# A change to a kernel

A Trainium2 kernel in raw Bass. Each change is traced through the code before it is run; then its result is given, and at the end why.

## The inputs

From the reference program:

~~~python
D_MODEL = 1024
BATCH = 1
SEQ = 256
DEPTH = 2
N_META = 16
N_MIXERS = 2
N_A_LAYERS = (DEPTH + 1) // 2
N_B_LAYERS = DEPTH // 2
DA_HEADS = 8
DA_HEAD_DIM = D_MODEL // (2 * DA_HEADS)
DA_V_DIM = 2 * DA_HEAD_DIM
Q_BLOCK = 128
SUBLN_EPS = 1e-5
RW_HEAD_DIM = 64
RW_HEADS = D_MODEL // RW_HEAD_DIM
RW_DECAY_LORA = 64
RW_AAA_LORA = 64
RW_GATE_LORA = 160
RW_N_MIX = 6
RW_LNX_EPS = 64e-5
D_FF = 2816
N_EXPERTS = 8
TOP_K = 2
D_FF_EXPERT = 3584
LN_EPS = 1e-5
DEEPNORM_ALPHA = (2.0 * DEPTH) ** 0.25
DEEPNORM_BETA = (8.0 * DEPTH) ** -0.25
N_EVEN = (DEPTH + 1) // 2
N_ODD = DEPTH // 2
MLA_HEADS = 8
MLA_Q_RANK = 384
MLA_KV_RANK = 256
MLA_NOPE = 64
MLA_ROPE = 32
MLA_V = 64
MLA_QK = MLA_NOPE + MLA_ROPE
RET_HEADS = 8
RET_DK = 64
RET_DV = 64
RET_CHUNK = 128
RET_DECAY_BASE = 5.0
GLA_HEADS = 4
GLA_DK = 128
GLA_DV = 256
GLA_GATE_RANK = 16
GLA_TAU = 16.0
GLA_CHUNK = 64
CONV_W = 3
ROPE_THETA = 10000.0
EPS = 1e-6
EVEN_OUT = MLA_HEADS * MLA_V + RET_HEADS * RET_DV
def setup_inputs(seed=0):
    out = dict(first_inputs(seed))
    for name, value in second_inputs(seed + 1).items():
        if name != "x":
            out[name + "_2"] = value
    return out
def setup_inputs(seed=0):
    import zlib
    import numpy as np
    out = dict(_drawn_inputs(seed))
    spreads = {}
    factors = {'attn_lam_k2': 5.596,
     'attn_subln_g': 2.674,
     'rw_k_k': 3.286,
     'rw_lnx_g': 3.473,
     'rw_lnx_b': 3.015,
     'mla_q_norm_2': 8.0,
     'mla_kv_norm_2': 8.0,
     'mla_q_head_norm_2': 8.0,
     'mla_k_head_norm_2': 8.0,
     'ret_out_norm_2': 18.808,
     'mix_norm_odd_2': 2.926,
     'gla_b_gate_fwd_2': 3.871,
     'gla_b_gate_bwd_2': 3.927,
     'gla_out_norm_2': 19.209,
     'ffn_conv_b_2': 13.97,
     'ffn_norm_2': 8.0}
    for name, (base, spread) in spreads.items():
        noise = np.random.default_rng([zlib.crc32(name.encode()), seed]).standard_normal(out[name].shape)
        drawn = base * np.exp(spread * noise) if base else spread * noise
        out[name] = __import__('jax').numpy.asarray(drawn.astype(out[name].dtype))
    for name, factor in factors.items():
        out[name] = (out[name] * factor).astype(out[name].dtype)
    return out
~~~

## The kernel

This version passes the check below. Parts that the changes do not touch are left out, as marked.

~~~python
import numpy as np
import concourse.bass as bass
from concourse import mybir
from contextlib import ExitStack, nullcontext
D, T0, T1, C = 1024, 272, 256, 56
FF, FE, NE = 2816, 3584, 8
ALPHA = float(4.0 ** 0.25)
LAM_INIT = 0.8 - 0.6 * float(np.exp(0.0))
BW = 3072
RING = 3
SLOTS = 2
PIECE = 1024
def tiles_of(name, get, nk, cols, wide=0):
    return [(name, get, nk, c0, cw, max(cw, wide)) for c0, cw in cols]
def cuts(n, w, c0=0):
# ... lines 16 to 89 left out
        for (name, get, nk, c0, cw, pw), x in b:
# ... lines 91 to 137 left out
    at, out = 0, {}
    for name, n, _ in items:
# ... lines 140 to 143 left out
    at, n = columns(items)
# ... lines 145 to 149 left out
def consts():
# ... lines 151 to 155 left out
    blk = ((p[:, None] // 64) == (p[None, :] // 64)).astype(f)
    i64, j64 = np.arange(64)[None, :], (p % 64)[:, None]
    c = [("ident", 128, lambda _: np.eye(128, dtype=f)),
         ("o1024", 128, full(1024)), ("o128", 128, full(128)), ("o256", 128, full(256)), ("o384", 128, full(384)),
         ("blk", 128, lambda _: blk), ("blk64", 128, lambda _: blk / f(64)),
         ("gm0", 64, lambda _: (j64 <= i64).astype(f)), ("gm1", 64, lambda _: (j64 > i64).astype(f))]
    for h in (16, 32):
        inv = (f(10000.0) ** (-np.arange(h, dtype=f) / f(h))).astype(f)
        c.append((f"inv{h}", h, lambda _, inv=inv: np.broadcast_to(inv[None], (128, len(inv)))))
    c.append(("centre", 128, lambda _: (np.eye(128) - blk / 64).astype(f)))
    head_of = (np.arange(30)[None, :] - 14 == p[:, None] // 64).astype(f)
    c.append(("heads64", 30, lambda _: head_of / f(64)))
    c.append(("s256", 7, lambda _: np.broadcast_to(((np.arange(7) == 3) / f(256)).astype(f)[None], (128, 7))))
    c.append(("before", 64, lambda _: np.broadcast_to((e8[None, :] < e8[:, None]).astype(f).reshape(1, 64), (128, 64))))
    c.append(("eps", 3, lambda _: np.broadcast_to(np.array([[1e-5, 1e-6, 64e-5]], f), (128, 3))))
    return c
def distances():
# ... lines 173 to 175 left out
        last = np.zeros((128, T0))
# ... lines 177 to 179 left out
    return [("negd", 4 * T0, lambda _: np.concatenate(far, axis=1).astype(f))]
def relatives():
    j2 = np.arange(256).reshape(2, 128).T
    rel = (np.arange(256)[None, None, :] - j2[:, :, None]).astype(np.float32)
    return [("relp", 512, lambda _: np.maximum(rel, 0).reshape(128, -1)),
            ("reln", 512, lambda _: np.maximum(-rel, 0).reshape(128, -1))]
def scan_consts():
    f = np.float32
# ... lines 188 to 194 stand in the diff
        c.append((f"lu{lv}", 64, lambda _, level=level: level(s, t).astype(f)))
        c.append((f"ld{lv}", 64, lambda _, level=level: level(t, s).astype(f)))
    at0 = np.ones(T0, f)
    at0[::C] = 0
    at1 = np.ones(T0, f)
    at1[[0, *range(T0 % C, T0, C)]] = 0
    for n, a in (("begin0", at0), ("begin1", at1)):
        c.append((n, T0, lambda _, a=a: np.broadcast_to(a[None], (128, T0))))
# ... lines 203 to 205 left out
def moe_consts():
    p = np.arange(128)
    f = np.float32
    return [("iota", 128, lambda _: np.broadcast_to(p.astype(f)[None], (128, 128))),
            ("lt", 128, lambda _: (p[:, None] < p[None, :]).astype(f)),
# ... lines 211 to 218 left out
        self.sem, self.n, self.at = sem, 0, {}
    def on(self, *key):
        self.n += 1
        if key:
            assert self.at.setdefault(key, self.n) == self.n, key
        return self.sem, 1
    def mark(self, *key):
        assert self.at.setdefault(key, self.n) == self.n, key
    def now(self):
        return self.sem, self.n
# ... lines 229 to 234 left out
    def wait_ge(self, *events):
        for sem, v in events:
            if v > self.past.get(id(sem), 0):
                self.eng.wait_ge(sem, v)
                self.past[id(sem)] = v
    def way(self):
        return Lane(self.eng, self.past)
class Counting:
# ... lines 243 to 245 left out
    tensor_copy = memset = tensor_reduce = reciprocal = copy_predicated = tensor_tensor_scan = step
# ... lines 247 to 255 left out
        self.at, self.gone = {}, {}
# ... lines 257 to 259 left out
    def take(self, key, n=1):
        b = self.turn
        if b % n or b + n > 8:
            b = -(-b // n) * n % 8
        self.turn = (b + n) % 8
        free = [ev for k in self.held[b:b + n] if k is not None for ev in self.gone.get(k, ())]
        self.held[b:b + n] = [key] * n
        self.at[key] = b
        return b, free
# ... lines 269 to 271 left out
def split_plan(blocks):
    flat = [(t, bi, x) for bi, (b, _) in enumerate(blocks) for t, x in b]
    high, low, slot, before = {}, {}, {}, {}
    at = {"next": 0, "piece": 0, "low": None, "ahead": True}
# ... lines 276 to 323 left out
def build(nc, x_d, ws_d, par_d, con_d, dis_d, scn_d, rel_d, ow_d, moe_d, pos_d, out_d):
# ... lines 325 to 328 left out
    with ctx:
# ... lines 330 to 339 left out
        AB = 8 * T0
        XW = AB + 112
        NL = 2 * SLOTS * BW + 4 * XW
# ... lines 343 to 348 left out
        scan_t = sb("scan_t", [128, NL])
# ... lines 350 to 360 left out
        ps_t = ctx.enter_context(nc.psum_tensor("ps", [128, 8, 512], fp32))
        PS = ps_t[:, :, :]
        def par(n):
            return par_t[:, pc[n][0]:pc[n][0] + pc[n][1]]
        def con(n):
            return con_t[:, cc[n][0]:cc[n][0] + cc[n][1]]
        def cut(t, off, *shape):
            n = int(np.prod(shape))
            assert off + n <= t.shape[1], (off, shape, t.shape)
            v = t[:, off:off + n]
            if len(shape) == 2:
                v = v.rearrange("p (a b) -> p a b", a=shape[0])
            if len(shape) == 3:
                v = v.rearrange("p (a b c) -> p a b c", a=shape[0], b=shape[1])
            return v
# ... lines 376 to 381 left out
        pe, dv, ac, po = (Signal(sem(f"s_{n}_done")) for n in ("pe", "dve", "act", "pool"))
        s_in = {n: sem(f"s_in_{n}") for n in ("x", "par", "con", "pos", "dis", "scn", "rel", "ow", "moe")}
# ... lines 384 to 390 left out
        psum = Banks()
# ... lines 392 to 395 left out
        flat, high_at, low_at, slot_of, slot_before = split_plan(blocks)
        tiles = {}
        for n, (t, _, _) in enumerate(flat):
# ... lines 399 to 498 left out
        def residual_pe(w, e, name, x, T, key, src, fill=None, each=0):
# ... lines 500 to 520 left out
        def layer_norm_dve(w, e, key, src, dst, small, T, x, then=None):
# ... lines 522 to 537 left out
        def layer_norm_act(w, e, key, src, dst, tmp, small, g, bb, x, *free, then=None):
# ... lines 539 to 542 left out
            e.activation(small, PS[:, psum[key, "var"], 0:small.shape[1]], ACT.Sqrt, bias=con("eps")[:, 0:1]).then_inc(*ac.on(key, "root"))
            psum.gone[key, "var"] = [ac.now()]
            for k in range(8):
                w.wait_ge(dv[key, "scaled", k])
                e.activation(dst[:, k, :], src[:, k, :], ACT.Identity, scale=par(g)[:, k:k + 1], bias=par(bb)[:, k:k + 1]).then_inc(*ac.on(key, "out", k))
# ... lines 548 to 590 left out
        X = cut(xt, 0, 8, T0)
# ... lines 592 to 620 left out
        def attention_pe(w, e):
# ... lines 622 to 674 left out
            for h in range(8):
                b, free = psum.take(("sub scale", h))
                w.wait_ge(*free, dv["sub scales"], IN_CON)
                e.matmul(PS[:, b, 0:T0], bc(con("ident")[0:8, h:h + 1], 128), a_small[0:8, :], start=True, stop=True).then_inc(*pe.on("sub scale", h))
# ... lines 679 to 681 left out
        def attention_dve(w, e):
            e.memset(PS, 0.0).then_inc(*dv.on("cleared"))
            for s in range(2):
                for v in (xh, xl):
                    e.memset(f32(v[s][:, AB:XW]), 0.0).then_inc(*dv.on())
# ... lines 687 to 722 left out
            def weigh(u):
                i = u % NB
                S, E, m = a_st[i], a_ex[i], a_sm[i]
# ... lines 726 to 731 left out
                e.scalar_tensor_tensor(out=S, in0=E[:, 1, :], scalar=m[:, 8:9], in1=E[:, 0, :], op0=MUL, op1=ADD).then_inc(*dv.on("weighed", u))
# ... lines 733 to 761 left out
        def attention_act(w, e):
# ... lines 763 to 773 left out
            for h in range(8):
                e.activation(slope[:, h, :], con("ident"), ACT.Copy, scale=-2.0 ** (-1 - h)).then_inc(*ac.on())
# ... lines 776 to 786 left out
            def turned(u):
                x, qi = UNITS[u]
                pt = PS[:, psum["turned", u], 0:384].rearrange("p (k q) -> p k q", k=3)
                dst = aP[x] if qi is None else aT[x % 2][:, :, 128 * qi:128 * qi + 128]
                w.wait_ge(pe["turned", u], *([pe["values", x - 2]] if qi is not None and x > 1 else []))
                e.activation(dst[:, 0:2, :], pt[:, 0:2, :], ACT.Copy).then_inc(*ac.on())
                e.activation(dst[0:16, 2, :], pt[0:16, 2, :], ACT.Copy).then_inc(*ac.on("turned", u))
                psum.gone["turned", u] = [ac.now()]
# ... lines 795 to 863 left out
        def ffn_dve(w, e):
# ... lines 865 to 867 left out
            e.tensor_tensor(own_share, own_share, par("mu10"), SUB).then_inc(*dv.on("own share"))
# ... lines 869 to 891 left out
        Rr, Kr, KK, Vr, Yb = (at(i * AB, 8, T0) for i in range(5))
# ... lines 893 to 896 left out
        CH = [(c0, min(C, T0 - c0)) for c0 in range(0, T0, C)]
# ... lines 898 to 958 left out
        def first_mix_dve(w, e, n):
            if 0 < n < 9:
                k = n - 1
                v, (m0, m1) = XS[:, k % 4, :], (par(f"mu{i}0")[:, k:k + 1] for i in range(2))
                w.wait_ge(ac["own share", k])
# ... lines 964 to 971 left out
        def first_mix_act(w, e, n):
            if n < 8:
                w.wait_ge(ac["ln01", "out", n], dv["own share"], *([dv["low", "mix0", n - 4]] if n > 3 else []))
                e.activation(XS[:, n % 4, :], X[:, n, :], ACT.Identity, scale=own_share[:, n:n + 1]).then_inc(*ac.on("own share", n))
# ... lines 976 to 1012 left out
        def project_act(w, e):
            first_mix_act(w, e, 8)
            w.wait_ge(*bar("ffn"))
            for m, dst in enumerate((Rr, Kr, Vr)):
# ... lines 1017 to 1050 left out
        sc, ns = columns(scan_consts())
        scn = cut(scan_t, 8 * 8 * T0, ns)
        def sn(name):
            return scn[:, sc[name][0]:sc[name][0] + sc[name][1]]
        ka_rest, ka_rest2 = (cut(scan_t, 8 * 8 * T0 + ns + 8 * i, 8) for i in range(2))
        ring_flat = ring[:, :, :].rearrange("p a b -> p (a b)")
# ... lines 1057 to 1062 stand in the diff
                    v = cut(t, o, *shape)
# ... lines 1064 to 1073 stand in the diff
                self.x_level, self.y_level = ("lu", "ld") if n == 0 else ("ld", "lu")
                self.x_side, self.y_side = (1, 0) if n == 0 else (0, 1)
# ... lines 1076 to 1086 stand in the diff
            return slice(64 * (i % 4), 64 * (i % 4) + n)
        def side(v, lv, s):
            m = 2 ** lv
            if len(v.shape) == 2:
                return v.rearrange("q (b s m) -> q b s m", s=2, m=m)[:, :, s, :]
            return v.rearrange("q i (b s m) -> q i b s m", s=2, m=m)[:, :, :, s, :]
        def halves(v, lv):
            return v.rearrange("q (i b m) -> q i b m", i=8, m=2 ** lv)
        def spread(v, lv):
            return v.rearrange("q x (i t) -> q (x i) t", i=4)[:, :, 0:32].rearrange("q i (b m) -> q i b m", m=2 ** lv)
        def level_mask(name, lv, s, n=8):
            m = side(sn(f"{name}{lv}").bitcast(u32), lv, s)
            return m[:, None, :, :].broadcast_to([128, n, 32 // 2 ** lv, 2 ** lv])
        def eights(b, n=64):
            return PS[:, b:b + 2, 0:256].rearrange("q x (i t) -> q x i t", i=4)[:, :, :, 0:n]
        def pairs(v):
            return v.rearrange("q (x i) t -> q x i t", x=2)
        def fours(v, lv):
            return v.rearrange("q x (i b m) -> q x i b m", i=4, m=2 ** lv)
# ... lines 1106 to 1108 left out
        ow = cut(Kr.rearrange("p a t -> p (a t)"), 0, nw)
# ... lines 1110 to 1112 left out
        def streams(steps, bonus, late):
# ... lines 1114 to 1116 left out
                next(runs[0])
            for _ in range(PREPARE + 2):
                for g in runs:
                    next(g)
            runs.append(bonus())
            while runs:
# ... lines 1123 to 1128 stand in the diff
                d = dirs[n]
                for hf in range(2):
                    for name, src in (("w2", HW), ("a2", HA)):
                        for i in range(4):
                            b, free = psum.take((name, n, hf, i))
                            w.wait_ge(*free)
                            c = 128 * (4 * hf + i)
                            e.matmul(PS[:, b, 0:T0], sn(name)[64 * n:64 * n + 64, c:c + 128], src[64 * n:64 * n + 64, :], start=True, stop=True).then_inc(
# ... lines 1137 to 1142 left out
                for ci, c in enumerate(d.order):
                    u = (n, ci)
                    c0, cn = CH[c]
                    cs = slice(c0, c0 + cn)
                    for q in range(2):
                        b, free = psum.take(("G", *u, q), 2)
# ... lines 1149 to 1185 stand in the diff
                        if lv < 5:
# ... lines 1187 to 1211 stand in the diff
                    yield
# ... lines 1213 to 1219 stand in the diff
                        b, free = psum.take(("S", *u), 2)
                        w.wait_ge(*free)
# ... lines 1222 to 1251 stand in the diff
                for k in range(8):
                    for n in range(2):
                        b, free = psum.take(("out a", n, k))
                        w.wait_ge(*free)
                        e.matmul(PS[:, b, 0:T0], sn("a2")[64 * n:64 * n + 64, 128 * k:128 * k + 128], HA[64 * n:64 * n + 64, :], start=True, stop=True).then_inc(
                            *pe.on("out a", n, k))
# ... lines 1258 to 1275 left out
        def scan_act(w, e):
            w.wait_ge(IN_SCN, IN_PAR)
            def steps(n):
                d = dirs[n]
                for hf in range(2):
                    d0 = slice(4 * hf, 4 * hf + 4)
                    t1, t2, cum = d.t1[hf], d.t2[hf], d.AR[:, 0, d0, :]
                    for name, dst, bias in (("w2", t1, f"w0{n}"), ("a2", t2, f"a0{n}")):
# ... lines 1284 to 1288 left out
                        if name == "a2":
                            w.wait_ge(ac.now(), dv["k_a rest"])
                            for i in range(4):
                                k = 4 * hf + i
                                e.activation(d.BK[:, 1, k, :], t2[:, i, :], ACT.Identity, scale=par("k_a")[:, k:k + 1], bias=ka_rest[:, k:k + 1]).then_inc(*ac.on())
# ... lines 1294 to 1296 left out
                    e.activation(d.AR[:, 1, d0, :], cum, ACT.Exp, scale=lam_w).then_inc(*ac.on("decay", n, hf))
# ... lines 1298 to 1302 left out
                def identity(ci):
                    if ci < NC:
                        w.wait_ge(*([pe["N", n, ci - 1]] if ci else [dv["prepared", n, 1]]))
                        for v in (d.X, d.Y):
                            e.activation(v, sn("id2")[:, None, :].broadcast_to([128, 8, 64]), ACT.Copy).then_inc(*ac.on())
                        ac.mark("identity", n, ci)
                identity(0)
                for ci, c in enumerate(d.order):
# ... lines 1311 to 1323 stand in the diff
                        w.wait_ge(pe["T", *u, lv])
                        b = psum["T", *u, lv]
                        e.activation(side(d.T.rearrange("q (x i) t -> q x (i t)", x=2), lv, d.y_side), PS[:, b:b + 2, 0:128].rearrange("q x (i m) -> q x i m", m=2 ** lv), ACT.Copy).then_inc(*ac.on("T", *u, lv))
                        psum.gone["T", *u, lv] = [ac.now()]
                        yield
                        yield
                    w.wait_ge(pe["Z", *u])
                    e.activation(pairs(d.Z), eights(psum["Z", *u]), ACT.Copy).then_inc(*ac.on("Z", *u))
# ... lines 1332 to 1338 stand in the diff
                        identity(ci + 1)
                        yield
                    if y_first(n, c):
                        w.wait_ge(pe["y", *u])
                        e.activation(pairs(Yb[:, :, c0:c0 + cn]), eights(psum["y", *u], cn), ACT.Copy).then_inc(*ac.on("y", c))
                        psum.gone["y", *u] = [ac.now()]
                    yield
            def bonus():
                for k in range(8):
# ... lines 1348 to 1354 left out
                    e.activation(VV[:, k, :], VV[:, k, :], ACT.Identity, scale=par("k_a")[:, k:k + 1], bias=ka_rest2[:, k:k + 1]).then_inc(*ac.on("key of out", k))
# ... lines 1356 to 1367 left out
        def scan_dve(w, e):
# ... lines 1369 to 1372 left out
            def steps(n):
                d = dirs[n]
                for hf in range(2):
                    d0 = slice(4 * hf, 4 * hf + 4)
                    kk, r = KK[:, d0, :], Rr[:, d0, :]
                    t1, t2 = d.t1[hf], d.t2[hf]
                    A, R, B, K = d.AR[:, 0, d0, :], d.AR[:, 1, d0, :], d.BK[:, 0, d0, :], d.BK[:, 1, d0, :]
                    for i in range(4):
# ... lines 1381 to 1384 left out
                        e.tensor_tensor_scan(cum, sn(f"begin{n}"), ld, 0.0, MUL, ADD).then_inc(*dv.on())
# ... lines 1386 to 1395 left out
                    m = (NC - 1) * C
                    if n == 0:
                        e.tensor_copy(d.PC[:, d0, 0:NC - 1], R[:, :, 0:m].rearrange("q i (c t) -> q i c t", t=C)[:, :, :, C - 1]).then_inc(*dv.on())
                        e.tensor_copy(d.PC[:, d0, NC - 1:NC], R[:, :, T0 - 1:T0]).then_inc(*dv.on())
                    else:
                        e.tensor_copy(d.PC[:, d0, 0:NC - 1], R[:, :, 0:m].rearrange("q i (c t) -> q i c t", t=C)[:, :, :, 0]).then_inc(*dv.on())
# ... lines 1402 to 1408 left out
                    e.scalar_tensor_tensor(out=A, in0=kk, scalar=-1.0, in1=t1, op0=MUL, op1=MUL).then_inc(*dv.on("prepared", n, hf))
                    yield
                for ci, c in enumerate(d.order):
                    u = (n, ci)
                    c0, cn = CH[c]
# ... lines 1414 to 1420 stand in the diff
                    w.wait_ge(ac["identity", *u], dv.now(), pe["Ut", *u])
                    b = psum["Ut", *u]
                    m = sn(f"{d.y_level}0")[:, 0:cn].bitcast(u32)
# ... lines 1424 to 1432 stand in the diff
                        yield
                        if lv < 5:
                            b = psum["Y", *u, lv]
                            w.wait_ge(pe["Y", *u, lv])
                            e.copy_predicated(side(d.Y, lv, d.y_side), level_mask(d.y_level, lv, d.y_side), spread(PS[:, b:b + 2, :], lv)).then_inc(*dv.on("Y", *u, lv))
# ... lines 1438 to 1448 stand in the diff
                    yield
                    if ci < NC - 1:
                        b = psum["S", *u]
                        decay = d.PC[:, :, c:c + 1].broadcast_to([128, 8, 64])
                        w.wait_ge(pe["S", *u])
                        if ci:
                            e.tensor_tensor(pairs(d.S), pairs(d.S), eights(b), ADD).then_inc(*dv.on())
                            psum.gone["S", *u] = [dv.now()]
                            w.wait_ge(dv.now())
                            e.tensor_tensor(d.S, d.S, decay, MUL).then_inc(*dv.on("S", *u))
                        else:
                            e.tensor_tensor(pairs(d.S), eights(b), pairs(decay), MUL).then_inc(*dv.on("S", *u))
                            psum.gone["S", *u] = [dv.now()]
                        yield
                    if not y_first(n, c):
                        b = psum["y", *u]
                        w.wait_ge(pe["y", *u], ac["y", c])
                        y = Yb[:, :, c0:c0 + cn]
                        e.tensor_tensor(pairs(y), pairs(y), eights(b, cn), ADD).then_inc(*dv.on())
                        psum.gone["y", *u] = [dv.now()]
                    yield
            def quad(k):
                if k >= 0:
                    w.wait_ge(pe["quad", k])
                    e.tensor_tensor(VV[:, k, :], PS[:, psum["quad", k], 0:T0], Vr[:, k, :], MUL).then_inc(*dv.on("bonus", k))
# ... lines 1474 to 1504 left out
        YG, SQ = (cut(scan_t, 2 * SLOTS * BW + i * XW, 8, T0) for i in (1, 3))
        x_ro = Parts("rwkv out", 0, 8, T0, 1)
        def out_pe(w, e):
            w.wait_ge(*bar("scan"))
            for k in range(8):
                b, free = psum.take(("centred", k))
                w.wait_ge(*free, IN_CON)
                e.matmul(PS[:, b, 0:T0], con("centre"), Yb[:, k, :], start=True, stop=True).then_inc(*pe.on("centred", k))
            b, free = psum.take(("y var",))
            w.wait_ge(*free)
            for k in range(8):
                w.wait_ge(ac["y square", k])
                last = e.matmul(PS[0:16, b, 0:T0], con("heads64")[:, 14 - 2 * k:30 - 2 * k], SQ[:, k, :], start=k == 0, stop=k == 7)
# ... lines 1518 to 1526 left out
        def out_act(w, e):
# ... lines 1528 to 1533 left out
            e.activation(rs[0:16, :], PS[0:16, psum["y var",], 0:T0], ACT.Sqrt, bias=con("eps")[0:16, 2:3]).then_inc(*ac.on("y root"))
# ... lines 1535 to 1570 left out
        def out_pool(w, e):
            w.wait_ge(*bar("scan"))
            w.wait_ge(IN_CON)
            e.tensor_copy(heads_out[0:16], bc(con("ident")[0:16, 0:16, None], 16, 64)).then_inc(*po.on("heads out"))
            po.mark("out")
        T = T1
# ... lines 1577 to 1584 left out
        def take(*shape):
            nonlocal moe_o
            v = cut(moe_ar, moe_o, *shape)
            moe_o += int(np.prod(shape))
            return v
        m_con = take(nm)
        iota, before, ones = (m_con[:, mc[n][0]:mc[n][0] + 128] for n in ("iota", "lt", "ones"))
# ... lines 1592 to 1594 left out
        s1, m_pos, m_place, row = take(8), take(24), take(2, 8), take(16)
# ... lines 1596 to 1631 left out
        def router_pe(w, e):
# ... lines 1633 to 1648 left out
            for j in range(2):
# ... lines 1650 to 1653 left out
                last.then_inc(*pe.on("by token", j))
# ... lines 1655 to 1664 left out
            w.wait_ge(*free, dv["chosen"], dv["by token", 1])
# ... lines 1666 to 1678 left out
        def router_dve(w, e):
            def by_token_low(j):
                b = psum["by token", j]
                w.wait_ge(ac["by token", j])
                e.tensor_tensor(by_token(xl, j).rearrange("p (n c) -> p n c", n=2), PS[:, b:b + 2, :],
                                f32(by_token(xh, j)).rearrange("p (n c) -> p n c", n=2), SUB).then_inc(*dv.on("by token", j))
# ... lines 1685 to 1699 left out
            for j in range(2):
# ... lines 1701 to 1705 left out
                e.tensor_tensor(g2[:, j], g2[:, j], con("before").rearrange("p (e j) -> p e j", e=8), MUL).then_inc(*dv.on())
# ... lines 1707 to 1742 left out
        def router_act(w, e):
            w.wait_ge(dv["logits less max"])
            e.activation(lg, lg, ACT.Exp).then_inc(*ac.on("router exp"))
            for j in range(2):
                src = PS[:, psum["by token", j]:psum["by token", j] + 2, :]
                w.wait_ge(pe["by token", j], pe["after", "rw_o"])
                e.activation(by_token(xh, j).rearrange("p (n c) -> p n c", n=2), src, ACT.Copy).then_inc(*ac.on("by token", j))
            for i, (a, z) in enumerate(SLICES):
                w.wait_ge(loaded_moe(0, i), pe["block", flat[tiles["rw_o"][-1]][1]])
                e.activation(sh[0][:, a:z], raw(0)[:, a:z], ACT.Copy).then_inc(*ac.on("moe high", i))
            for j in range(2):
                src = PS[:, psum["by token", j]:psum["by token", j] + 2, :]
                w.wait_ge(dv["by token", j])
# ... lines 1756 to 1764 left out
        pf, vf, af, of = few_of
# ... lines 1766 to 1823 left out
        def few_act(w, e):
# ... lines 1825 to 1840 left out
            def kept(x):
                w.wait_ge(pf["down", NF * (x + 1) - 1], af["choice turned", x], *([pf["scattered", x - 1, 1]] if x else []))
                e.activation(OE[0].rearrange("p (n c) -> p n c", n=2), PS[:, 4:6, :], ACT.Identity, scale=gate_of[x % 2]).then_inc(*af.on("kept", x))
# ... lines 1844 to 2053 left out
        def moe_end_act(w, e):
# ... lines 2055 to 2057 left out
            e.activation(row[:, 10:11], con("o1024")[:, 0:1], ACT.Sqrt).then_inc(*ac.on())
# ... lines 2059 to 2062 left out
            e.activation(row[:, 6:8], row[:, 4:6], ACT.Sqrt, scale=1.0 / 1024, bias=con("eps")[:, 0:1]).then_inc(*ac.on("row root"))
            split_high(w, e, "after moe", pieces=(2,))
            for p in range(4):
                if p % 2 == 0:
                    w.wait_ge(pe["summed", p])
                    for d in (2 * p, 2 * p + 1):
                        src, g, b = summed(d)
                        e.activation(X2[:, d, :], src, ACT.Identity, bias=b, scale=g).then_inc(*ac.on("n_even", "input", d))
# ... lines 2071 to 2079 left out
        class Scaled:
# ... lines 2081 to 2086 left out
            def high_act(self, w, e, k, *free):
                w.wait_ge(self.input(k), IN_PAR, *free)
                e.activation(self.x.h[:, k, :], self.src[:, k, :], ACT.Identity, scale=self.gain(k)).then_inc(*ac.on("high", self.x.name, k))
# ... lines 2090 to 2098 left out
            def scale_act(self, w, e):
                w.wait_ge(pe[self.key, "var"], IN_CON)
                e.activation(self.scale, PS[:, psum[self.key, "var"], 0:T], ACT.Sqrt, bias=con("eps")[:, 1:2]).then_inc(*ac.on(self.key, "root"))
# ... lines 2102 to 2105 left out
            def by_token_pe(self, w, e):
# ... lines 2107 to 2110 left out
                last.then_inc(*pe.on(self.key, "by token"))
            def by_token_dve(self, w, e, out):
                w.wait_ge(pe[self.key, "by token"])
                e.tensor_copy(out, PS[:, psum[self.key, "by token"], 0:2]).then_inc(*dv.on(self.key, "by token"))
# ... lines 2115 to 2177 left out
        def even_pe(w, e):
# ... lines 2179 to 2246 left out
            def rscore(g):
                b, free = psum.take(("ret score", g), 2)
                w.wait_ge(*free, ac["ret turned", 1, 1])
                for j in range(2):
                    for c in range(2):
                        rows = slice(64 * c, 64 * c + 64)
# ... lines 2253 to 2276 left out
            for k in range(4):
                b, free = psum.take(("ret scale", k))
                w.wait_ge(*free, dv["ret scales"], po["head rows"])
# ... lines 2280 to 2282 left out
        def even_act(w, e):
# ... lines 2284 to 2296 left out
            for n, i in enumerate(tiles["e_t"]):
# ... lines 2298 to 2307 left out
                w.wait_ge(pe["e_t", n, 1], dv["n_even", "by token"])
                e.activation(KQV[:, 1, a:a + cw], PS[:, psum["e_t", n, 1], 0:cw], ACT.Identity, scale=e_token[:, 1:2]).then_inc(*ac.on("e_t", n))
# ... lines 2310 to 2317 left out
            e.activation(lr_scale, PS[:, psum["low rank",], 0:4], ACT.Sqrt, bias=con("eps")[:, 1:2]).then_inc(*ac.on("low rank root"))
            psum.gone["low rank",] = [ac.now()]
            def head_root(a):
                m = heads[a][2]
                w.wait_ge(dv["head sums", a])
                e.activation(ss[:, 1, m:m + 2], ss[:, 0, m:m + 2], ACT.Sqrt, scale=1.0 / 96, bias=con("eps")[:, 1:2]).then_inc(*ac.on("head roots", a))
# ... lines 2324 to 2335 left out
            for n, i in enumerate(tiles["ukv"]):
                split_high(w, e, i)
                for j in range(2):
                    v, r = PS[:, psum["ukv", n, j], 0:512].rearrange("p (h c) -> p h c", h=4), lr_scale[:, 2 + j:3 + j]
                    w.wait_ge(pe["ukv", n, j])
                    e.activation(KM[:, j, 4 * n:4 * n + 4, 0:64], v[:, :, 0:64], ACT.Identity, scale=r).then_inc(*ac.on())
                    e.activation(VM[:, j, 4 * n:4 * n + 4, :], v[:, :, 64:128], ACT.Identity, scale=r).then_inc(*ac.on())
# ... lines 2343 to 2402 left out
            e.activation(e_small[0:8, :], PS[0:8, psum["ret squares",], 0:T], ACT.Sqrt, bias=con("eps")[0:8, 1:2]).then_inc(*ac.on("ret root"))
# ... lines 2404 to 2411 left out
        def even_dve(w, e):
            w.wait_ge(dv.now(), IN_POS, IN_CON)
            e.tensor_copy(posf[:, 0:2], pos_t[:, 0:2]).then_inc(*dv.on())
            def angle(i):
# ... lines 2416 to 2418 left out
                for j in range(2):
                    e.tensor_scalar(a[:, j, :], con(f"inv{hlf}"), posf[:, j:j + 1], None, MUL).then_inc(*dv.on())
# ... lines 2421 to 2538 left out
            def distances(g):
                D = Dt[g % 3]
# ... lines 2541 to 2578 left out
        def even_pool(w, e):
# ... lines 2580 to 2586 left out
            e.tensor_copy(head_rows[0:8], bc(con("ident")[0:8, 0:8, None], 8, 64)).then_inc(*po.on("head rows"))
# ... lines 2588 to 2699 left out
        one = at(o + 48, T)
# ... lines 2701 to 2715 left out
        def odd_pe(w, e):
# ... lines 2717 to 2738 left out
            for n in range(2):
# ... lines 2740 to 2742 left out
                for c in range(4):
                    rows = slice(64 * (c % 2), 64 * (c % 2) + 64)
# ... lines 2745 to 2759 left out
            def state(i):
                w.wait_ge(*([dv["gla state", i - 1]] if i > 1 else [ac["gla state"]] if i else [*free, ac["keys turned", 1, 1]]))
                for h in range(4):
                    for n in range(2):
                        c = (i, 3 - i)[n]
                        rows = slice(64 * (c % 2), 64 * (c % 2) + 64)
# ... lines 2766 to 2779 left out
            for j in range(2):
                for h in range(4):
                    for v in range(2):
                        for c in (2 * j, 2 * j + 1):
                            rows = slice(64 * (c % 2), 64 * (c % 2) + 64)
# ... lines 2785 to 3150 left out
~~~

## The check

Each version is built for the chip and then run in the instruction-level simulator with its race detector on. The run must end, and the outputs must be finite and agree with the reference within bounds. A version can fail by a data race, a semaphore race, a deadlock, NaN or inf, wrong values, a read of memory that it has not written, or a refusal by the build. The simulator fills memory that was never written with NaN and refuses most reads of bytes that still belong to an earlier tile.

## Change 1, to the kernel above

~~~diff
--- before.py
+++ after.py
@@ -188,7 +188,8 @@
     s, t = (np.arange(128) % 64)[:, None], np.arange(64)[None, :]
     c = [("gm0", 2 * C, lambda _: np.concatenate([s < t[:, 0:C], s <= t[:, 0:C]], axis=1).astype(f)),
          ("gm1", 2 * C, lambda _: np.concatenate([s > t[:, 0:C], s >= t[:, 0:C]], axis=1).astype(f)),
-         ("id2", 64, lambda _: (s == t).astype(f))]
+         ("id2", 64, lambda _: (s == t).astype(f)),
+         ("rows", 8, lambda _: np.concatenate([s < n for n in (C, T0 % C) * 4], axis=1).astype(f))]
     for lv in range(6):
         def level(a, b, lv=lv):
             return ((a >> (lv + 1)) == (b >> (lv + 1))) & (((a >> lv) & 1) == 0) & (((b >> lv) & 1) == 1)
@@ -1057,6 +1058,7 @@
         class Direction:
             def __init__(self, n, t, o):
                 self.BK, self.AR = cut(scan_t, n * 4 * AB, 2, 8, T0), cut(scan_t, n * 4 * AB + 2 * AB, 2, 8, T0)
+                self.flat = cut(scan_t, n * 4 * AB, 4 * AB)
                 self.t1, self.t2 = ([cut(t, o + (2 * hf + i) * 4 * T0, 4, T0) for hf in range(2)] for i in range(2))
                 def tile(*shape):
                     nonlocal o
@@ -1064,10 +1066,11 @@
                     o += int(np.prod(shape))
                     return v
                 self.G = tile(8, 2, 2 * C)
-                self.X, self.Y, self.T, self.N = (tile(8, 64) for _ in range(4))
+                self.X, self.Y, self.T = (tile(8, 64) for _ in range(3))
                 self.Z = self.T
                 self.BKt = tile(8, 2, 64)
-                self.Vt, self.S = tile(8, 64), tile(8, 64)
+                self.NV = tile(16, 64)
+                self.S = tile(8, 64)
                 self.PC = cut(scan_t, 8 * 8 * T0 + ns + 16, 8, NC) if n == 0 else tile(8, NC)
                 self.order = range(NC) if n == 0 else range(NC - 1, -1, -1)
                 self.mask = sn(f"gm{n}")
@@ -1076,11 +1079,15 @@
         dirs = [Direction(0, ring_flat, BW + 256), Direction(1, arena, tail_o)]
         HEADS = [(i + 4 * x, p) for i in range(4) for x in range(2) for p in range(2)]
         STRAIGHT = [(i, p) for i in range(8) for p in range(2)]
-        STRAIGHT_LAST = STRAIGHT[8:] + STRAIGHT[:8]
+        SAME = [(i, p) for i, p in HEADS if i // 4 != p]
+        OTHER = [(i, p) for i, p in HEADS if i // 4 == p]
+        TILES = [i + 4 * x for i in range(4) for x in range(2)]
         def own(p, n=64):
             return slice(64 * p, 64 * p + n)
-        def turned(i, p, n=64):
-            return own(p if i < 4 else 1 - p, n)
+        def part(j, i, n=64):
+            return own(j ^ (i // 4), n)
+        def y_slot(i, p):
+            return 4 * p + i % 4
         def bank(b, i):
             return b + i // 4
         def col(i, n=64):
@@ -1123,6 +1130,9 @@
                 runs = [g for g in runs if next(g, "end") != "end"]
         def y_first(n, c):
             return c < 3 if n == 0 else c > 2
+        def window(d, j, i, c0):
+            a = j * AB + i * T0 + c0
+            return d.flat[:, a:a + 64]
         def scan_pe(w, e):
             w.wait_ge(ac["project"], IN_SCN)
             def steps(n):
@@ -1149,37 +1159,39 @@
                         w.wait_ge(*free)
                         for i, p in HEADS:
                             if i // 2 % 2 == q:
+                                x = 256 * (i % 2) + 128 * p
                                 for j in range(2):
-                                    x = 256 * (i % 2) + 128 * j
-                                    out = PS[turned(i, p, cn), bank(b, i), x:x + 2 * C].rearrange("s (r t) -> s r t", r=2)[:, :, 0:cn]
-                                    last = e.matmul(out, d.BK[own(p), j, i, cs], d.AR[own(p), :, i, cs], start=True, stop=True)
+                                    out = PS[part(j, i), bank(b, i), x:x + 2 * C].rearrange("s (r t) -> s r t", r=2)[:, :, 0:cn]
+                                    last = e.matmul(out, window(d, j, i, c0)[own(p)], d.AR[own(p), :, i, cs], start=True, stop=True)
                         last.then_inc(*pe.on("G", *u, q))
                         if q == 0:
-                            b, free = psum.take(("Vt", *u), 2)
+                            b, free = psum.take(("Vt", *u))
                             w.wait_ge(*free)
-                            for i, p in HEADS:
-                                last = e.matmul(PS[turned(i, p, cn), bank(b, i), col(i)], Vr[own(p), i, cs], con("ident")[own(p), own(p)], start=True, stop=True)
+                            rows = min(64, T0 - c0)
+                            for i in TILES:
+                                x = 128 * (i % 4)
+                                last = e.matmul(PS[part(1, i, rows), b, x:x + 128], Vr[:, i, c0:c0 + rows], con("ident"), start=True, stop=True)
                             last.then_inc(*pe.on("Vt", *u))
                         yield
                     b, free = psum.take(("Ut", *u), 2)
                     w.wait_ge(*free)
                     for i, p in HEADS:
-                        last = e.matmul(PS[turned(i, p, cn), bank(b, i), col(i, cn)], d.AR[own(p), 0, i, cs], d.BK[own(p), 0, i, cs], start=True, stop=True)
+                        last = e.matmul(PS[part(0, i, cn), b + p, col(i, cn)], d.AR[own(p), 0, i, cs], d.BK[own(p), 0, i, cs], start=True, stop=True)
                     last.then_inc(*pe.on("Ut", *u))
                     b, free = psum.take(("BKt", *u), 2)
                     w.wait_ge(*free)
                     for j in range(2):
-                        for i, p in HEADS:
-                            x = 128 * (i % 4) + 64 * j
-                            last = e.matmul(PS[turned(i, p, cn), bank(b, i), x:x + 64], d.BK[own(p), j, i, cs], con("ident")[own(p), own(p)], start=True, stop=True)
+                        for i in TILES:
+                            x = 128 * (i % 4)
+                            last = e.matmul(PS[part(j, i), bank(b, i), x:x + 128], window(d, j, i, c0), con("ident"), start=True, stop=True)
                     last.then_inc(*pe.on("BKt", *u))
                     yield
                     for lv in range(1, 6):
                         b, free = psum.take(("T", *u, lv), 2)
                         w.wait_ge(*free, dv["Y", *u, lv - 1])
                         for i, p in HEADS:
-                            last = e.matmul(fours(PS[own(p, cn), b:b + 2, 0:128], lv)[:, i // 4, i % 4], d.G[turned(i, p, cn), i, 0, 0:cn],
-                                            side(d.Y[turned(i, p, cn), i, :], lv, d.y_side), start=True, stop=True)
+                            last = e.matmul(fours(PS[own(p, cn), b:b + 2, 0:128], lv)[:, i // 4, i % 4], d.G[part(0, i, cn), i, p, 0:cn],
+                                            side(d.Y[part(0, i, cn), y_slot(i, p), :], lv, d.y_side), start=True, stop=True)
                         last.then_inc(*pe.on("T", *u, lv))
                         yield
                         w.wait_ge(ac["T", *u, lv], dv["X", *u, lv - 1])
@@ -1187,25 +1199,25 @@
                             b, free = psum.take(("Y", *u, lv), 2)
                             w.wait_ge(*free)
                             for i, p in HEADS:
-                                last = e.matmul(spread(PS[turned(i, p), b:b + 2, :], lv)[:, i], d.X[own(p, cn), i, :],
+                                last = e.matmul(spread(PS[part(0, i), b:b + 2, :], lv)[:, y_slot(i, p)], d.X[own(p, cn), i, :],
                                                 side(d.T[own(p, cn), i, :], lv, d.y_side), start=True, stop=True)
                             last.then_inc(*pe.on("Y", *u, lv))
                         b, free = psum.take(("X", *u, lv), 2)
                         w.wait_ge(*free)
                         for i, p in HEADS:
-                            last = e.matmul(spread(PS[turned(i, p), b:b + 2, :], lv)[:, i], d.T[own(p, cn), i, :], side(d.X[own(p, cn), i, :], lv, d.x_side), start=True, stop=True)
+                            last = e.matmul(spread(PS[own(p), b:b + 2, :], lv)[:, i], d.T[own(p, cn), i, :], side(d.X[own(p, cn), i, :], lv, d.x_side), start=True, stop=True)
                         last.then_inc(*pe.on("X", *u, lv))
                         yield
                     b, free = psum.take(("Z", *u), 2)
                     w.wait_ge(*free, ac["Vt", *u])
                     for i, p in HEADS:
-                        last = e.matmul(PS[own(p, cn), bank(b, i), col(i)], d.G[turned(i, p, cn), i, 1, 0:cn], d.Vt[turned(i, p, cn), i, :], start=i % 4 == 0, stop=not ci and i % 4 == 3)
+                        last = e.matmul(PS[own(p, cn), bank(b, i), col(i)], d.G[part(1, i, cn), i, p, 0:cn], d.NV[part(1, i, cn), 2 * i + p, :], start=i % 4 == 0, stop=not ci and i % 4 == 3)
                     if ci:
                         last.then_inc(*pe.on())
                         across = pe.now()
                         w.wait_ge(dv["S", n, ci - 1])
-                        for i, p in STRAIGHT:
-                            if (i, p) == (4, 0):
+                        for i, p in SAME + OTHER:
+                            if (i, p) == OTHER[0]:
                                 w.wait_ge(across)
                             last = e.matmul(PS[own(p, cn), bank(b, i), col(i)], d.AR[own(p), 0, i, cs], d.S[own(p), i, :], start=False, stop=i % 4 == 3)
                     last.then_inc(*pe.on("Z", *u))
@@ -1213,7 +1225,7 @@
                     b, free = psum.take(("N", *u), 2)
                     w.wait_ge(*free, ac["Z", *u], dv["X", *u, 5])
                     for i, p in HEADS:
-                        last = e.matmul(PS[turned(i, p, cn), bank(b, i), col(i)], d.X[own(p, cn), i, 0:cn], d.Z[own(p, cn), i, :], start=True, stop=True)
+                        last = e.matmul(PS[part(0, i), b + p, col(i)], d.X[own(p, cn), i, :], d.Z[own(p, cn), i, :], start=True, stop=True)
                     last.then_inc(*pe.on("N", *u))
                     yield
                     if ci < NC - 1:
@@ -1222,30 +1234,21 @@
                     by, free = psum.take(("y", *u), 2)
                     w.wait_ge(*free)
                     if ci:
-                        for i, p in STRAIGHT_LAST:
+                        for i, p in STRAIGHT:
                             last = e.matmul(PS[own(p), bank(by, i), col(i, cn)], d.S[own(p), i, :], d.AR[own(p), 1, i, cs], start=i % 4 == 0, stop=False)
-                            if (i, p) == (7, 1):
-                                last.then_inc(*pe.on())
-                                straight = pe.now()
-                        w.wait_ge(straight)
-                    for i, p in HEADS:
-                        t = turned(i, p, cn)
-                        e.matmul(PS[own(p), bank(by, i), col(i, cn)], d.Vt[t, i, :], d.G[t, i, 1, C:C + cn], start=not ci and i % 4 == 0, stop=False)
+                        last.then_inc(*pe.on())
+                        straight = pe.now()
+                    w.wait_ge(ac["N", *u])
                     if ci < NC - 1:
                         w.wait_ge(ac["BKt", *u])
-                        for i, p in HEADS:
-                            t = turned(i, p, cn)
-                            e.matmul(PS[own(p), bank(b, i), col(i)], d.BKt[t, i, 1, :], d.Vt[t, i, :], start=i % 4 == 0, stop=False)
-                        w.wait_ge(ac["N", *u])
-                        for i, p in HEADS:
-                            t = turned(i, p, cn)
-                            last = e.matmul(PS[own(p), bank(b, i), col(i)], d.BKt[t, i, 0, :], d.N[t, i, :], start=False, stop=i % 4 == 3)
+                        for i, p in STRAIGHT:
+                            last = e.matmul(PS[own(p), bank(b, i), col(i)], d.BKt[:, i, p, :], d.NV[:, 2 * i + p, :], start=i % 4 == 0, stop=i % 4 == 3)
                         last.then_inc(*pe.on("S", *u))
                         yield
-                    w.wait_ge(ac["N", *u])
-                    for i, p in HEADS:
-                        t = turned(i, p, cn)
-                        last = e.matmul(PS[own(p), bank(by, i), col(i, cn)], d.N[t, i, :], d.G[t, i, 0, C:C + cn], start=False, stop=i % 4 == 3)
+                    if ci:
+                        w.wait_ge(straight)
+                    for i, p in STRAIGHT:
+                        last = e.matmul(PS[own(p), bank(by, i), col(i, cn)], d.NV[:, 2 * i + p, :], d.G[:, i, p, C:C + cn], start=not ci and i % 4 == 0, stop=i % 4 == 3)
                     last.then_inc(*pe.on("y", *u))
                     yield
             def bonus():
@@ -1311,13 +1314,16 @@
                     u = (n, ci)
                     c0, cn = CH[c]
                     w.wait_ge(pe["Vt", *u])
-                    e.activation(pairs(d.Vt), eights(psum["Vt", *u]), ACT.Copy).then_inc(*ac.on("Vt", *u))
+                    real = sn("rows")[:, int(cn < C):int(cn < C) + 1]
+                    for x in range(2):
+                        e.activation(d.NV[own(1 - x), 8 * x:8 * x + 8, :].rearrange("q i t -> q (i t)"), PS[own(1 - x), psum["Vt", *u], :], ACT.Identity, scale=real[own(1 - x)]).then_inc(*ac.on())
+                    ac.mark("Vt", *u)
                     psum.gone["Vt", *u] = [ac.now()]
                     yield
                     yield
                     w.wait_ge(pe["BKt", *u])
                     b = psum["BKt", *u]
-                    e.activation(d.BKt.rearrange("q (x i) j t -> q x (i j t)", x=2), PS[:, b:b + 2, :], ACT.Copy).then_inc(*ac.on("BKt", *u))
+                    e.activation(d.BKt.rearrange("q (x i) p t -> q x (i p t)", x=2), PS[:, b:b + 2, :], ACT.Copy).then_inc(*ac.on("BKt", *u))
                     psum.gone["BKt", *u] = [ac.now()]
                     yield
                     for lv in range(1, 6):
@@ -1332,7 +1338,10 @@
                     psum.gone["Z", *u] = [ac.now()]
                     yield
                     w.wait_ge(pe["N", *u])
-                    e.activation(pairs(d.N), eights(psum["N", *u]), ACT.Copy).then_inc(*ac.on("N", *u))
+                    b = psum["N", *u]
+                    for x in range(2):
+                        e.activation(d.NV[own(x), 8 * x:8 * x + 8, :].rearrange("q (i p) t -> q p i t", p=2), PS[own(x), b:b + 2, 0:256].rearrange("q p (i t) -> q p i t", i=4), ACT.Identity, scale=real[own(x)]).then_inc(*ac.on())
+                    ac.mark("N", *u)
                     psum.gone["N", *u] = [ac.now()]
                     yield
                     if ci < NC - 1:
@@ -1414,7 +1423,7 @@
                     for q in range(2):
                         b = psum["G", *u, q]
                         w.wait_ge(pe["G", *u, q])
-                        e.tensor_tensor(d.G.rearrange("s (x q i) j t -> s x q (i j) t", x=2, q=2)[:, :, q], PS[:, b:b + 2, :].rearrange("s x (i t) -> s x i t", i=4)[:, :, :, 0:2 * C],
+                        e.tensor_tensor(d.G.rearrange("s (x q i) p t -> s x q (i p) t", x=2, q=2)[:, :, q], PS[:, b:b + 2, :].rearrange("s x (i t) -> s x i t", i=4)[:, :, :, 0:2 * C],
                                         d.mask[:, None, None, :].broadcast_to([128, 2, 4, 2 * C]), MUL).then_inc(*dv.on())
                         psum.gone["G", *u, q] = [dv.now()]
                         yield
@@ -1424,9 +1433,10 @@
                     e.copy_predicated(pairs(d.Y[:, :, 0:cn]), m[:, None, None, :].broadcast_to([128, 2, 4, cn]), eights(b, cn)).then_inc(*dv.on("Y", *u, 0))
                     psum.gone["Ut", *u] = [dv.now()]
                     m = side(sn(f"{d.x_level}0")[:, 0:C].bitcast(u32), 0, d.x_side)[:, None, :, :].broadcast_to([128, 4, C // 2, 1])
-                    e.copy_predicated(side(d.X[:, 0:4, 0:C], 0, d.x_side), m, side(d.G[:, 0:4, 0, 0:C], 0, d.x_side)).then_inc(*dv.on())
-                    for p in range(2):
-                        e.copy_predicated(side(d.X[own(p), 4:8, 0:C], 0, d.x_side), m[own(1 - p)], side(d.G[own(1 - p), 4:8, 0, 0:C], 0, d.x_side)).then_inc(*dv.on())
+                    for x in range(2):
+                        for p in range(2):
+                            k, h = slice(4 * x, 4 * x + 4), own(x)
+                            e.copy_predicated(side(d.X[own(p), k, 0:C], 0, d.x_side), m[h], side(d.G[h, k, p, 0:C], 0, d.x_side)).then_inc(*dv.on())
                     dv.mark("X", *u, 0)
                     yield
                     for lv in range(1, 6):
@@ -1438,11 +1448,7 @@
                             psum.gone["Y", *u, lv] = [dv.now()]
                         w.wait_ge(pe["X", *u, lv])
                         b = psum["X", *u, lv]
-                        m = level_mask(d.x_level, lv, d.x_side, 4)
-                        e.copy_predicated(side(d.X[:, 0:4, :], lv, d.x_side), m, spread(PS[:, b:b + 2, :], lv)[:, 0:4]).then_inc(*dv.on())
-                        for p in range(2):
-                            e.copy_predicated(side(d.X[own(p), 4:8, :], lv, d.x_side), m[own(1 - p)], spread(PS[own(1 - p), b:b + 2, :], lv)[:, 4:8]).then_inc(*dv.on())
-                        dv.mark("X", *u, lv)
+                        e.copy_predicated(side(d.X, lv, d.x_side), level_mask(d.x_level, lv, d.x_side), spread(PS[:, b:b + 2, :], lv)).then_inc(*dv.on("X", *u, lv))
                         psum.gone["X", *u, lv] = [dv.now()]
                         yield
                     yield
~~~

### Trace

1. The hunks, in order.
 - `scan_consts` gains `rows`, 8 columns: even ones are `s < 56`, odd ones `s < 48`.
 - `Direction` gains `flat`. `N` and `Vt` merge into `NV` [16,64].
 - `STRAIGHT_LAST` and `turned` go; `SAME`, `OTHER`, `TILES`, `part`, `y_slot` and `window` arrive.
 - PE: G is placed at `part(j, i)` with p in the columns. Vt takes one bank. Ut, BKt, T, Y, X, Z, N, S and y get new places. The y and S sums contract over 128 rows.
 - ACT: Vt and N copies go into `NV` with `scale=real`, and BKt is relabelled.
 - DVE: the G view, X at level 0 and X at later levels.

2. Space. Before, the tiles held G 1792, X, Y, T, N 2048, BKt 1024, Vt and S 1024. After: 1792, X, Y, T 1536, BKt 1024, NV 1024, S 512. The sums are equal. `ns` grows by 8 columns, or 32 bytes. The total depends on left-out constants, so it is not formed, but the growth is small. `rows` concatenates eight [128,1] arrays along axis 1 to [128,8], and the comprehension's `n` is local. This closes.

3. Does `window` leave its buffer? AB = 8*272 = 2176. First: j=0, i=0, c0=0 gives 0:64. Last: j=1, i=7, c0=224 gives start 2176+1904+224 = 4304 and end 4368 = 2*AB+16. `flat` has 4*AB = 8704 columns, so the access stays inside. The last 16 columns are `AR[:, 0, 0, 0:16]`, whose writer is the DVE `prepared` step of hf 0. For j=0, i=7 the tail is `BK[:, 1, 0, 0:16]`, first written by the ACT `Identity` on BK. Both are preparation writes made before the chunk loop; the PE wait for them stands in left-out lines. The extra rows are finite neighbours.

4. Do the extra rows spoil sums? For n=1 the mask `s > t` leaves rows 56 to 63 of G nonzero. S and y now contract over all 128 rows, pairing `NV` with `G` and `BKt`. `NV` is written through `scale=real[...]`, with column `int(cn < C)`: 56 rows kept for cn=56, 48 for cn=48. The garbage meets zero. For cn=48, Vt writes 48 rows while ACT reads 64; the rest is old PSUM, finite since `e.memset(PS, 0.0)`. N writes 64 rows because lhsT is the full `X[own(p, cn), i, :]`. Values hold.

5. Do the layouts agree? G: x = 256*(i%2)+128*p matches `(i p) t` with 128-column slots. For i=5, p=1: bank b+1, column 384, and the DVE puts it at `G[:, 5, 1]`. Y: Ut goes to bank b+p, column slot i%4, so `eights` puts it at 4p+i%4 = `y_slot`, on rows `own(i//4)`. X level 0 reads `G[h, k, p]` with h = own(x), which is `part(0, i)`. In `NV`, V sits on `own(1 - x)` and N on `own(x)`, opposite halves; BKt has B on `part(0, i)` and K on `part(1, i)`. They pair correctly.

6. Which PE row tile writes which bank and partition half? The Trainium skill's PSUM page says two TensorE writes from different row tiles into one bank × quadrant collide, and that software must synchronise them. Queue order is not enough across row tiles of one tiling mode in one bank × quadrant. The code honours this in Z, which waits on `across` before changing row tile within a bank half.
 - Ut: row p, bank b+p. One row tile per bank.
 - T: row i//4, bank i//4. Same.
 - Y: row p, slot 4p+i%4, so bank p. Same.
 - X: row p, column half p. One row tile per half.
 - Z: row 1-(i//4), bank i//4. `SAME` has p = 1-(i//4), the same row tile. `OTHER` waits for `across`.
 - N: row p, bank b+p.
 - Vt, BKt, S: full 128 rows throughout their own banks.
 - y: the straight part uses row p, then `w.wait_ge(straight)` precedes the full-row matmuls.

7. The same question for G. Operands are `window(d, j, i, c0)[own(p)]` and `d.AR[own(p), :, i, cs]`, so the row tile is p. The output is `PS[part(j, i), bank(b, i), x:...]`. With q=0 and chunk 0:
 - (i=0, p=0, j=0): row 0, partitions 0-63, bank b, columns 0:112.
 - (0, 0, j=1): row 0, partitions 64-127, bank b.
 - (0, 1, j=0): row 1, partitions 0-63, bank b, columns 128:240.
 - (0, 1, j=1): row 1, partitions 64-127, bank b.
 - (4, 0, j=0): row 0, partitions 64-127, bank b+1.
 - (4, 1, j=0): row 1, partitions 64-127, bank b+1.
 The first and third share bank b × quadrants 0 and 1 from different row tiles. Could a wait separate them? Inside the `for i, p in HEADS` loop there is none; the only signal is `last.then_inc(*pe.on("G", *u, q))` after the loop. Disjoint columns do not help, since the collision is per bank × quadrant.

8. Did the old lines have this? Old output was `turned(i, p, cn)`: i=0, p=0 within partitions 0-63 and p=1 within 64-127 of bank b; i=4 swapped them in bank b+1. Each bank half met one row tile. The change moved p from the partitions to the columns but kept `bank(b, i)`, so the separation is gone. The Trainium skill's TensorE page says matmuls on different row groups overlap, starting about 4 ns apart, though they complete in order. Each G matmul streams 112 columns, so the third can run while the first still writes. In-order completion does not keep the writes apart.

9. Middle and last trips. With q=1 the pairs (2,0)/(2,1) and (6,0)/(6,1) repeat the clash, for every chunk and both directions. With cn=48 they stream 96 columns and still clash.

10. Remaining reuse. ACT writes `NV` for chunk ci+1 after `pe["Vt", ...]`, issued after the previous chunk's y matmuls; matmuls complete in program order, so the V half is free. The N half waits on a still later matmul. The final y waits `ac["N", *u]`, and ACT issues Vt before N with `ac.mark` after both copies, which covers both halves. `psum.gone` for Vt frees its single bank after both reads. These close, and no wait cycle appears: ACT's N needs only PE's N, issued before y.

11. Weighing. The values, layouts, space and masks hold. The one fault is G: unordered writes from row tiles 0 and 1 into one bank × quadrant, present in the first chunk on every schedule and ahead of any value comparison. The forecast is a PSUM bank conflict reported as a data race at the first G matmuls. The remaining doubt is whether the detector flags two TensorE writes at disjoint columns; the `across` and `straight` waits suggest that it does.

Verdict before the run: it fails with a data race (chance of passing: 12 in 100).

### Result

The version failed with a data race.

~~~text
PsumBankConflict: PSUM bank conflict (core 0): PE WRITE(ps) and the earlier PE WRITE(ps) both use PSUM bank 6, partitions 0-31, and nothing orders them: the earlier instruction is PE instruction #3338 and engine PE is only synchronized with PE instructions through #3317. PSUM collision: two Tensor Engine matmuls from different row tiles (stationary operands at SBUF partitions 0 and 64, tiling mode 64x64) write the same PSUM bank quadrant (partitions 0-63 and 0-63) without ordering. The PE array runs different row tiles of one tiling mode concurrently; on trn2 this is NRT error 1004 (PSUM_COLLISION) at 4 or more fp32 columns per matmul and silently wrong sums at 1-2 columns.
Prior Instruction I-3706 :  PE Matmult wait:S[s_dve_done]>=524 out=[dt.float32@ps_set+3072:[[4096, 64], [1, 112]]] in=[dt.float32@scan_t_set+4352:[[21440, 64], [2176, 2], [1, 56]], dt.float32@scan_t_set:[[21440, 64], [1, 64]]] start_tensor_calc=True stop_tensor_calc=True tile_size=(64, 64) tile_position=(0, 0) 
Current Instruction I-3708 :  PE Matmult out=[dt.float32@ps_set+3200:[[4096, 64], [1, 112]]] in=[dt.float32@scan_t_set+1376512:[[21440, 64], [2176, 2], [1, 56]], dt.float32@scan_t_set+1372160:[[21440, 64], [1, 64]]] start_tensor_calc=True stop_tensor_calc=True tile_size=(64, 64) tile_position=(64, 0) 
~~~

## Trying a fix

Steps 7 and 8 found this fault. I-3706 and I-3708, both PE, use `tile_position` (0, 0) and (64, 0) and write `ps_set+3072` and `ps_set+3200`: bank 6, columns 0 and 128, the `128 * p` offset. The repair gives each `q` pass one row tile.

~~~diff
--- before.py
+++ after.py
@@ -1159,6 +1159,6 @@
                         w.wait_ge(*free)
                         for i, p in HEADS:
-                            if i // 2 % 2 == q:
-                                x = 256 * (i % 2) + 128 * p
+                            if p == q:
+                                x = 128 * (i % 4)
                                 for j in range(2):
                                     out = PS[part(j, i), bank(b, i), x:x + 2 * C].rearrange("s (r t) -> s r t", r=2)[:, :, 0:cn]
@@ -1424,5 +1424,5 @@
                         b = psum["G", *u, q]
                         w.wait_ge(pe["G", *u, q])
-                        e.tensor_tensor(d.G.rearrange("s (x q i) p t -> s x q (i p) t", x=2, q=2)[:, :, q], PS[:, b:b + 2, :].rearrange("s x (i t) -> s x i t", i=4)[:, :, :, 0:2 * C],
+                        e.tensor_tensor(pairs(d.G[:, :, q, :]), PS[:, b:b + 2, :].rearrange("s x (i t) -> s x i t", i=4)[:, :, :, 0:2 * C],
                                         d.mask[:, None, None, :].broadcast_to([128, 2, 4, 2 * C]), MUL).then_inc(*dv.on())
                         psum.gone["G", *u, q] = [dv.now()]
~~~

Pass q now uses only row tile q. Eight heads with two j values fill four 128-column slots in both halves of two banks, so nothing overlaps. The DVE copies bank x, slot i to `G[:, 4x+i, q]`, again with three free dimensions, and the later readers find the same layout. Instruction counts and bank takes stay equal. The main risk is a fault that the early stop hid, in the full-row sums or in left-out waits for the wider windows. Chance of passing: 84 in 100.

The patched version passed the check.

The run confirms that the patched version passes, but it was not run on a chip. The patch cures the fault without a wait. Pass `q` takes the heads of `p == q`, so row tile q alone writes its two banks. It gives up one overlap: a pass no longer mixes row tiles 0 and 1. G's layout and the full-row sums stay. Both hunks were tested together, and no printed line shows another such place.

## Why change 1 failed

Two TensorE writes from different row tiles may not be in one bank × quadrant at once. The rule is in the Trainium skill's PSUM page and in the message. Before the change, `turned(i, p, cn)` kept p=0 and p=1 of one i on opposite partition halves, one row tile to each half of a bank. A chip would be harmed too: it gives error 1004 at 4 or more columns, and each matmul here writes 112.

The trace in hindsight. The forecast was right. Step 7 decided it with its "first and third" matmuls, the pair that the message reports, and step 8 showed what had separated them before. Both hold. Step 1 is wrong on T, Z, S and y: they keep their output places. Their operands change, and in Z, S and y so does the order or the number of the matmuls. Step 3 rested on a left-out wait for the preparation writes. Step 11's doubt, whether the detector flags disjoint columns, is settled: it does. The clashes of q=1 and later chunks in step 9 were not reached in the failing run. The patched version leaves alone the layouts of Ut, Y, X, N and S and the `across` and `straight` waits, which steps 5, 6 and 10 covered, and it passes with them.

To carry over. When a change moves a matmul's output or the rows of its stationary operand, list row tile, bank and quadrants for each matmul that may run beside it. Moving the index that selects the row tile from the output's partitions to its columns, as here, is one such case. Writes of two row tiles of one tiling mode to one bank × quadrant need another bank, another quadrant, or a semaphore wait or an explicit drain between them, even at disjoint columns.
